# A change to a kernel

A Trainium2 kernel in raw Bass. Each change is traced through the code before it is run; then its result is given, and at the end why.

## The inputs

From the reference program:

~~~python
D_MODEL = 1024
BATCH = 1
SEQ = 256
DEPTH = 2
GRID_W = 64
CTX_LEN = 256
N_EVEN = (DEPTH + 1) // 2
N_ODD = DEPTH // 2
EPS = 1e-6
A_CH = D_MODEL // 2
CONV_K = 31
B_CH = D_MODEL // 2
B_HEADS = 8
B_HD = B_CH // B_HEADS
CHUNK = 128
IN_E = 2 * A_CH + 2 * B_CH
QK_NOPE = 128
QK_ROPE = 64
V_HD = 128
MLA_HEADS = D_MODEL // V_HD
Q_RANK = 384
KV_RANK = 256
IN_O = Q_RANK + KV_RANK + QK_ROPE
ROPE_AXIS = QK_ROPE // 2
ROPE_FREQS = ROPE_AXIS // 2
ROPE_BASE = 10000.0
Q_BLOCK = 128
ATTN_SCALE = (QK_NOPE + QK_ROPE) ** -0.5
D_FF = 2816
N_EXPERTS = 8
TOP_K = 2
D_EXPERT = 3584
DEPTH_2 = 1
HEAD_DIM = 64
ATTN_SCALE_2 = HEAD_DIM ** -0.5
SWA_HEADS = 8
SWA_KV_HEADS = 2
SWA_WINDOW = 128
SWA_Q = SWA_HEADS * HEAD_DIM
SWA_KV = SWA_KV_HEADS * HEAD_DIM
SSM_WIDTH = 512
SSM_GROUP = 16
SSM_GROUPS = SSM_WIDTH // SSM_GROUP
SSM_STATE = 64
DT_MIN = 0.001
DT_MAX = 0.1
MOBA_HEADS = 8
MOBA_KV_HEADS = 2
MOBA_BLOCK = 256
MOBA_TOPK = 3
MOBA_Q_CHUNK = 64
MOBA_Q = MOBA_HEADS * HEAD_DIM
def setup_inputs(seed=0):
    out = dict(first_inputs(seed))
    for name, value in second_inputs(seed + 1).items():
        if name != "x":
            out[name + "_2"] = value
    return out
def setup_inputs(seed=0):
    import zlib
    import numpy as np
    out = dict(_drawn_inputs(seed))
    spreads = {}
    factors = {'e_conv_b': 8.0,
     'e_ln_a_g': 7.093,
     'e_ln_a_b': 7.167,
     'e_ln_v_g': 8.0,
     'e_ln_v_b': 8.0,
     'e_b_s': 8.0,
     'o_g_q': 8.0,
     'o_g_kv': 8.0,
     'norm_mix_2': 5.911,
     'sinks_2': 77.425,
     'lam_re_2': 64.0,
     'lam_im_2': 37.52,
     'log_step_2': 39.384,
     'b_re_2': 52.28,
     'b_im_2': 53.024,
     'c_re_2': 52.872,
     'c_im_2': 51.68,
     'norm_ffn_2': 8.721,
     'norm_final_2': 22.541}
    for name, (base, spread) in spreads.items():
        noise = np.random.default_rng([zlib.crc32(name.encode()), seed]).standard_normal(out[name].shape)
        drawn = base * np.exp(spread * noise) if base else spread * noise
        out[name] = __import__('jax').numpy.asarray(drawn.astype(out[name].dtype))
    for name, factor in factors.items():
        out[name] = (out[name] * factor).astype(out[name].dtype)
    return out
~~~

## The kernel

This version passes the check below. Parts that the changes do not touch are left out, as marked.

~~~python
from contextlib import ExitStack
from types import SimpleNamespace
import numpy as np
import concourse.bass as bass
from concourse import mybir
F32 = mybir.dt.float32
I32 = mybir.dt.int32
ALU = mybir.AluOpType
ACT = mybir.ActivationFunctionType
AX = mybir.AxisListType.X
P = 128
D = 1024
T = 256
KT = D // P
DEPTH = 2
EPS = 1e-6
CONV_K = 31
PAD = CONV_K // 2
B_HEADS = 8
MLA_HEADS = 8
NOPE, ROPE, V_HD = 128, 64, 128
Q_RANK, KV_RANK = 384, 256
MLA_SCALE = (NOPE + ROPE) ** -0.5
D_FF = 2816
FT = D_FF // P
N_EXPERTS = 8
D_EXPERT = 3584
ET = D_EXPERT // P
HEAD = 64
SCALE2 = HEAD ** -0.5
N_HEADS2 = 16
SWA_WINDOW = 128
SSM_TILES = 16
SSM_L = 128
FF2 = 4096
SLOPES = 2.0 ** (-8.0 * np.arange(1, N_HEADS2 + 1) / N_HEADS2)
RING = 3
SLOT = 4096
CH_ADA0, CH_Z, CH_ADA1, CH_OUT0 = 0, 12, 16, 28
CH_UP, CH_DOWN, CH_KV, CH_Q, CH_UKV, CH_UQ, CH_WO = 30, 41, 47, 48, 49, 50, 52
N_FIRST = 54
TWO_PARTS = range(CH_UP, CH_DOWN)
UPS, DOWNS = D_EXPERT // 256, ET // 4
PER_EXPERT = UPS + DOWNS
C2_A, C2_B, C2_QA, C2_QM, C2_GATE, C2_SWA, C2_MOBA, C2_GLU, C2_SSM, C2_OUT, C2_FF1, C2_FF2 = (
    0, 1, 2, 3, 4, 10, 11, 12, 13, 14, 16, 24)
N_SECOND = 32
def parts(n):
    return 2 if n in TWO_PARTS else 1
def landed(n):
    return 16 * sum(parts(m) for m in range(n % RING, n + 1, RING))
def expert_landed(j):
    return 16 * sum(2 if m < UPS else 1 for m in range(j % RING, j + 1, RING))
FIRST_TOTAL = [landed(N_FIRST - RING + s) for s in range(RING)]
EXPERT_TOTAL = [expert_landed(PER_EXPERT - RING + s) for s in range(RING)]
def expert_chunk_ready(it, j):
    return FIRST_TOTAL[j % RING] + expert_landed(j) + it * EXPERT_TOTAL[j % RING]
def columns(sizes):
    at, out = 0, {}
    for name, n in sizes:
        out[name] = (at, at + n)
        at += n
    return out, at
CONST_COLS, N_CONST = columns([("ident", P), ("tri", P), ("iota", P), ("iota8", 8), ("swa_dist", 384),
                               ("moba_dist", 384), ("rot", ROPE), ("cos", T), ("sin", T)])
PARAM_COLS, N_PARAM = columns([("c", 16), ("norm_g", 32), ("b_ada", 96), ("final_g", 8), ("norm_mix", 8),
                               ("norm_ffn", 8), ("norm_final", 8), ("conv_b", 4), ("ln_a_g", 4),
                               ("ln_a_b", 4), ("d_skip", 4), ("g_q", 3), ("g_kv", 2), ("conv_w", 4 * CONV_K),
                               ("lam_re", 16), ("lam_im", 16), ("log_step", 16), ("sinks", 8),
                               ("router", KT * N_EXPERTS)])
FAR = 1e33
NORMS = [(KT, 2, True), (KT, 2, True), (KT, 2, True), (2, 2, False), (3, 1, False), (KT, 1, True),
         (KT, 1, False), (KT, 1, False), (KT, 1, False), (KT, 1, False)]
(N_MIX0, N_FFN0, N_MIX1, N_KV, N_Q, N_MOE, N_END1, N_MIX2, N_FFN2, N_END2) = range(10)
def tiles_before(n):
    return sum(kt for kt, _, _ in NORMS[:n])
def modulated_before(n):
    return sum(kt for kt, _, mod in NORMS[:n] if mod)
X_MIX0, X_FFN0, X_MIX1, X_MOE, X_MIX2, X_FFN2 = (KT * i for i in range(1, 7))
PROJ = ([(C2_A, "dup", 0, ("ka", 0)), (C2_A, "dup", 64, ("ka", 1)), (C2_A, "tok", 128, ("va", 0)),
# ... lines 81 to 83 left out
        + [(C2_QA, "feat", 128 * i, ("qa", i)) for i in range(4)]
        + [(C2_QM, "feat", 128 * i, ("qm", 2 + i)) for i in range(2)]
        + [(C2_QM, "dup", 256, ("km", 0)), (C2_QM, "dup", 320, ("km", 1)), (C2_QM, "tok", 384, ("vm", 0))]
        + [(C2_GATE + i // 4, "feat", 128 * (i % 4), ("gate", i)) for i in range(24)])
CHUNK_ITEMS = [[t for t, p in enumerate(PROJ) if p[0] == c] for c in range(C2_SWA)]
ROUNDS = 8
U_ITEM = {j: t for t, p in enumerate(PROJ) for j in range(4) if p[3] == ("u", j)}
def round_items(r):
    return CHUNK_ITEMS[C2_QA + r] if r < ROUNDS else []
SEMAPHORES = """small_in x_in w_in0 w_in1 w_in2 w2_in0 w2_in1 w2_in2 mixer_in dist_in ssm_in ones_ready silu_c
 ada_used mod_ready norm_sq norm_sum norm_std norm_scaled h_ready x_updated
 z_ready sig_ready pad_zero a_ready v_act v_var v_std v_ln u_act sgu_ready bo_ready conv_ready
 lna_sum lna_mean lna_centered lna_sq lna_std lna_scaled cat_ready mix_ready
 ffn_up ffn_silu ffn_free ffn_down
 lat_ready lat_sb rot_ready kpe_ready kn_ready kn_sb v_ready v_sb q_ready q_sb qr_ready
 s_ready m_ready exp_ready p_ready pt_ready pt_sb pv_ready o_sb wo_ready
 logits_ready htok_t htok_sb gap_ready gap_exp masks_ready rank_ready passes_ready
 select_ready gather_ready gather_sb up_ready up_silu h_free ht_ready ht_sb down_used ye_sb y_ready y_added
 ssm_theta ssm_theta2 ssm_sin ssm_f ssm_expanded e_ready bb_t bb_sb
 proj_ready proj_sb xs_ready xs_used hs_ready y_psum y_sb
 as_ready am_ready ae_ready ap_ready apt_ready apt_sb ao_ready ao_sb
 br_ready glu_sig br_free wout_ready ff1_ready ff1_relu ff1_free ff2_used out_stored diag_ready""".split()
def build(nc, A, out):
    with ExitStack() as ctx:
        def sb(name, *shape, dt=F32):
            return ctx.enter_context(nc.sbuf_tensor(name, list(shape), dt))
        S = SimpleNamespace(**{n: ctx.enter_context(nc.semaphore(n)) for n in SEMAPHORES})
        w_in = [S.w_in0, S.w_in1, S.w_in2]
        w2_in = [S.w2_in0, S.w2_in1, S.w2_in2]
        psum = ctx.enter_context(nc.psum_tensor("psum", [P, 8, 512], F32))
        def bank(b):
            return psum[:, b, :]
        def bank2(b):
            return psum[:, b, :].rearrange("p (s t) -> p s t", s=2)
        ring = sb("ring", P, RING, SLOT)
        X = sb("X", P, 2, KT, T)
        H = sb("H", P, 2, KT, T)
        const = sb("const", P, N_CONST)
        param = sb("param", P, N_PARAM)
        ones = sb("ones", P, P)
        mod = sb("mod", P, DEPTH, 48, 2)
        gain = sb("gain", P, 4, KT, 2)
        rstd = sb("rstd", P, 2, 512)
        silu_c = sb("silu_c", P, KT, 2)
        small = sb("small", P, 320)
        region = sb("region", P, 25600)
        def reg(at, *shape):
            n = int(np.prod(shape))
            v = region[:, at:at + n]
            if len(shape) == 2:
                v = v.rearrange("p (a b) -> p a b", a=shape[0])
            if len(shape) == 3:
                v = v.rearrange("p (a b c) -> p a b c", a=shape[0], b=shape[1])
            return v
        def cn(name):
            a, b = CONST_COLS[name]
            return const[:, a:b]
        def pr(name):
            a, b = PARAM_COLS[name]
            return param[:, a:b]
        ident = cn("ident")
        sq = reg(0, KT, 512)
        apad = reg(4096, 4, 2, T + 2 * PAD)
# ... lines 147 to 194 left out
        ff_h, ff_relu = reg(0, 32, T), reg(8192, 6, T)
        def sm(at, *shape):
            v = small[:, at:at + int(np.prod(shape))]
            if len(shape) == 2:
                v = v.rearrange("p (a b) -> p a b", a=shape[0])
            return v
        v_stats, v_mv, v_rs = sm(0, 4, 6), sm(24, 4, 2), sm(32, 4)
        row_max, neg_max, row_sum = sm(36, 4), sm(40, 4), sm(44, 4)
        logits, work8, eq8 = sm(48, 2, 8), sm(64, 2, 8), sm(80, 2, 8)
        first8, second8 = sm(96, 2, 8), sm(112, 2, 8)
        mask8, gate8, rank8 = sm(128, 2, 8), sm(144, 2, 8), sm(160, 2, 8)
        top1, top2, where1, gap, g1, g2 = (sm(176 + 2 * i, 2) for i in range(6))
        count8, most, passes_f = sm(188, 8), sm(196, 1), sm(197, 1)
        a_max, a_neg, a_sum, a_sink = sm(198, 2, 2), sm(202, 2, 2), sm(206, 2, 2), sm(210, 2, 2)
        sink8 = sm(214, 8)
        mag, f_re, f_im = sm(224, 16), sm(240, 16), sm(256, 16)
        sin1, cos1 = sm(272, 16), sm(288, 16)
        scr = sb("scr", P, 10, 16)
        passes = sb("passes", P, 1, dt=I32)
        block = ctx.enter_context(nc.Block())
        def slot(n, k=KT, width=None):
            v = ring[:, n % RING, :]
            width = width or SLOT // k
            return v[:, 0:k * width].rearrange("p (k n) -> p k n", k=k)
        def cols(w, c, n, rows=None):
            w = w if rows is None else w[rows[0]:rows[1], :]
            return w[:, bass.ds(c, n)].rearrange("(k p) n -> p k n", p=P)
        @block.sync
        def _(sp):
# ... lines 224 to 227 left out
            def put_in(n, dst, src):
                sp.dma_start(dst, src).then_inc(w_in[n % RING], 16)
            def ada(n, layer, c):
                put_in(n, slot(n), cols(A["w_ada"][layer], c, 512))
            for n in range(RING):
                ada(n, 0, 512 * n)
            with sp.Fori(1, 12 // RING) as i:
                for q in range(RING):
                    sp.wait_ge(S.ada_used, RING * i + q - RING + 1)
# ... lines 237 to 253 left out
            def up(n, c, w1, w3):
                put_in(n, slot(n)[:, :, 0:256], cols(w1, c, 256))
                put_in(n, slot(n)[:, :, 256:512], cols(w3, c, 256))
# ... lines 257 to 285 left out
            put_in(CH_WO + 1, slot(CH_WO + 1), cols(A["o_w_o"][0], 512, 512))
            def expert(e, it):
                for j in range(PER_EXPERT):
                    if j < RING:
                        sp.wait_ge(S.down_used, DOWNS * it + DOWNS + j - RING + 1)
                    elif j < UPS + RING:
                        sp.wait_ge(S.up_ready, UPS * it + j - RING + 1)
                    else:
                        sp.wait_ge(S.down_used, DOWNS * (it + 1) + j - RING - UPS + 1)
                    if j < UPS:
                        up(j, 256 * j, A["o_exp_w1"][0, e], A["o_exp_w3"][0, e])
                    else:
                        d = j - UPS
                        put_in(j, slot(j, 4, D), A["o_exp_w2"][0, e, 512 * d:512 * d + 512, :].rearrange(
                            "(k p) n -> p k n", p=P))
            with sp.Fori(0, N_EXPERTS) as e:
                expert(e, e)
            sp.wait_ge(S.passes_ready, 1)
            n_passes = sp.value_load(passes[0:1, 0:1], min_val=1, max_val=2)
            with sp.If(n_passes > 1):
                with sp.Fori(0, N_EXPERTS) as e:
                    expert(e, e + N_EXPERTS)
            def put_in2(n, dst, src):
                sp.dma_start(dst, src).then_inc(w2_in[n % RING], 16)
            w_in_cols = {C2_A: 512, C2_B: 1024, C2_QA: 0, C2_QM: 1536}
            sp.wait_ge(S.x_updated, X_MIX1 + 1)
            for n in range(C2_SWA):
                if n >= RING:
                    sp.wait_ge(S.proj_ready, CHUNK_ITEMS[n - RING][-1] + 1)
                put_in2(n, slot(n), cols(A["w_in_2"][0], w_in_cols.get(n, 2048 + 512 * (n - C2_GATE)), 512))
            for n, w in ((C2_SWA, "w_o_swa_2"), (C2_MOBA, "w_o_moba_2"), (C2_GLU, "w_glu_2"), (C2_SSM, "w_o_ssm_2")):
# ... lines 317 to 342 left out
        def _(pe):
            def group(dst, pairs):
                for i, (lhsT, rhs) in enumerate(pairs):
                    mm = pe.matmul(dst, lhsT, rhs, start=(i == 0), stop=(i == len(pairs) - 1))
                return mm
            def norm(n, squares):
                kt, sets, _ = NORMS[n]
                w = sets * T
                if n:
                    pe.wait_ge(S.norm_std, n)
                for k in range(kt):
                    pe.wait_ge(S.norm_sq, tiles_before(n) + k + 1)
                    mm = pe.matmul(bank(7)[:, 0:w], ones[:, :], squares[:, k, 0:w], start=(k == 0), stop=(k == kt - 1))
                mm.then_inc(S.norm_sum, 1)
            def h_tiles(n):
                pe.wait_ge(S.h_ready, tiles_before(n) + NORMS[n][0])
# ... lines 359 to 361 left out
            def ada(n, layer, j):
                for i in range(4):
                    mm = group(psum[:, layer, bass.ds(8 * j + 2 * i, 2)],
                               [(slot(n)[:, k, i * P:(i + 1) * P], silu_c[:, k, :]) for k in range(KT)])
                mm.then_inc(S.ada_used, 1)
# ... lines 367 to 429 left out
            def ffn_up(n, at, first):
                for i in range(2):
                    b = 2 * ((first + i) % 3)
                    pe.wait_ge(S.ffn_free, at + i + 1)
                    for w in range(2):
                        c = 256 * w + P * i
                        group(bank2(b + w), [(slot(n)[:, k, c:c + P], H[:, :, k, :]) for k in range(KT)]
                              ).then_inc(S.ffn_up, 1)
# ... lines 438 to 477 left out
            pe.wait_ge(S.lat_sb, 6)
            pe.matmul(psum[0:64, 2, 0:T], cn("rot")[0:64, :], k_pe[0:64, 0, :], start=True, stop=True).then_inc(S.rot_ready, 1)
            n = CH_UKV
            pe.wait_ge(w_in[n % RING], landed(n))
# ... lines 482 to 523 left out
            UNITS = 2 * MLA_HEADS
# ... lines 525 to 561 left out
            for t in range(2):
                mm = group(bank(0)[:, 8 * t:8 * t + 8], [(H[:, 0, k, t * P:(t + 1) * P],
                           pr("router").rearrange("p (k e) -> p k e", k=KT)[:, k, :]) for k in range(KT)])
            mm.then_inc(S.logits_ready, 1)
            for i in range(4):
                for j in range(4):
                    t, k = divmod(4 * i + j, KT)
                    mm = pe.transpose(psum[:, 1 + i, j * P:(j + 1) * P], H[:, 0, k, t * P:(t + 1) * P], ident)
                mm.then_inc(S.htok_t, 1)
            pe.wait_ge(S.masks_ready, 1)
            group(bank(5)[:, 0:8], [(cn("tri"), mask8[:, 0, :])])
            group(bank(5)[:, 8:16], [(cn("tri"), mask8[:, 1, :]), (ones[:, :], mask8[:, 0, :])])
            group(bank(5)[:, 16:24], [(ones[:, :], mask8[:, 0, :]), (ones[:, :], mask8[:, 1, :])]).then_inc(S.rank_ready, 1)
            def expert(it):
                pe.wait_ge(S.select_ready, it + 1)
                pe.wait_ge(S.y_added, 4 * it + 3)
                for b in range(2):
                    for j in range(4):
                        k = 4 * b + j
                        mm = group(psum[:, b, j * P:(j + 1) * P],
                                   [(h_tok[:, t, k * P:(k + 1) * P], pick[:, t, :]) for t in range(2)])
                    mm.then_inc(S.gather_ready, 1)
                for t in range(2):
                    mm = pe.transpose(psum[:, 4, t * P:(t + 1) * P], put[:, t, :], ident)
                mm.then_inc(S.gather_ready, 1)
                pe.wait_ge(S.gather_sb, 3 * it + 3)
                def turn(j):
                    pe.wait_ge(S.h_free, UPS * it + j + 3)
                    pe.wait_ge(S.ht_sb, UPS * it + j + 1)
                    for i in range(2):
                        mm = pe.transpose(psum[:, 4 + j % 2, i * P:(i + 1) * P], e_h[:, j % 2, i * P:(i + 1) * P], ident)
                    mm.then_inc(S.ht_ready, 1)
                for j in range(UPS):
                    pe.wait_ge(w_in[j % RING], expert_chunk_ready(it, j))
                    pe.wait_ge(S.h_free, UPS * it + j + 1)
                    group(bank(2 + j % 2), [(xg[:, k, :], slot(j)[:, k, :]) for k in range(KT)]).then_inc(S.up_ready, 1)
                    if j:
                        turn(j - 1)
                for d in range(DOWNS):
                    j = UPS + d
                    pe.wait_ge(w_in[j % RING], expert_chunk_ready(it, j))
                    if d == 1:
                        turn(UPS - 1)
                    pe.wait_ge(S.ht_sb, UPS * it + 2 * d + 4)
                    for half in range(2):
                        for k in range(4):
                            mm = pe.matmul(bank(6 + half), he_T[:, 4 * d + k, :], slot(j, 4, D)[:, k, half * 512:half * 512 + 512],
                                           start=(d == 0 and k == 0), stop=(d == DOWNS - 1 and k == 3))
                    mm.then_inc(S.down_used, 1)
                pe.wait_ge(S.ye_sb, 2 * it + 2)
                for b in range(4):
                    for j in range(2):
                        i = 2 * b + j
                        mm = pe.matmul(psum[:, b, j * T:(j + 1) * T], ye[:, i * P:(i + 1) * P], putT, start=True, stop=True)
                    mm.then_inc(S.y_ready, 1)
            pe.wait_ge(S.passes_ready, 1)
            pe.wait_ge(S.htok_sb, 4)
            n_passes = pe.value_load(passes[0:1, 0:1], min_val=1, max_val=2)
            with pe.Fori(0, n_passes) as ps:
                with pe.Fori(0, N_EXPERTS) as e:
                    expert(N_EXPERTS * ps + e)
            pe.wait_ge(S.x_updated, X_MOE)
            norm(N_END1, sq_moe)
            pe.wait_ge(S.ssm_expanded, 1)
            for i in range(8):
                if i >= 4:
                    pe.wait_ge(S.bb_sb, i - 3)
                for j in range(4):
                    v, k = divmod(4 * i + j, SSM_TILES)
                    mm = pe.transpose(psum[:, i % 4, j * P:(j + 1) * P], b_wide[:, v, k, :], ident)
# ... lines 632 to 652 left out
            def state_input(r):
                j = r // 2
                pe.wait_ge(S.proj_sb, U_ITEM[j] + 1)
                if r:
                    pe.wait_ge(S.xs_used, r)
                for v in range(2):
                    for i in range(2):
                        mm = pe.matmul(psum[:, 4 + v, i * T:(i + 1) * T], bb_T[:, v, 2 * r + i, :], u_T[:, j, :],
                                       start=True, stop=True)
                mm.then_inc(S.xs_ready, 1)
            def state_output(j):
                pe.wait_ge(S.hs_ready, 4 * (j + 1))
                pe.wait_ge(S.diag_ready, 1)
                if j:
                    pe.wait_ge(S.y_sb, j)
                pe.wait_ge(S.ao_sb, 2 * j + 1)
                pairs = [(c_wide[v][:, 4 * j + i, :], ssm_h[:, v, i, :]) for i in range(4) for v in range(2)]
                group(bank(3)[:, T:2 * T], pairs + [(diag_d[:, j, :], u_T[:, j, :])]).then_inc(S.y_psum, 1)
            def head_parts(a):
                q, k, v = (qa, ka, va) if a < 8 else (qm, km, vm)
                lo = 64 * (a % 2)
                return q[:, (a % 8) // 2, :], k, v, slice(lo, lo + 64), (a % 8) // 4
            def scores(a):
                q, k, _, rows, g = head_parts(a)
                if a >= 2:
                    pe.wait_ge(S.am_ready, a - 1)
                pe.matmul(bank(a % 2)[:, 0:P], q[rows, 0:P], k[rows, g, 0:P], start=True, stop=True)
                pe.matmul(bank(a % 2)[:, P:P + T], q[rows, P:T], k[rows, g, :], start=True, stop=True).then_inc(S.as_ready, 1)
            def turn2(a):
                pe.wait_ge(S.ap_ready, a + 1)
                if a:
                    pe.wait_ge(S.apt_sb, a)
                for i in range(3):
                    mm = pe.transpose(psum[:, 2, i * P:(i + 1) * P], p2[:, a % 2, i * P:(i + 1) * P], ident)
                mm.then_inc(S.apt_ready, 1)
            def values(a):
                _, _, v, rows, g = head_parts(a)
                pe.wait_ge(S.apt_sb, a + 1)
                if a >= 2 and a % 2 == 0:
                    pe.wait_ge(S.ao_sb, a // 2)
                    pe.wait_ge(S.y_sb, (a // 2 + 1) // 2)
                w = [v[:, i, g * HEAD:(g + 1) * HEAD] for i in range(2)]
                pt = [pT2[:, a % 2, i * P:(i + 1) * P] for i in range(3)]
                group(psum[rows, 3, 0:P], [(w[0], pt[0])])
                group(psum[rows, 3, P:T], [(w[0], pt[1]), (w[1], pt[2])]).then_inc(S.ao_ready, 1)
# ... lines 698 to 722 left out
            def branch(n, first, src, order):
                pe.wait_ge(w2_in[n % RING], 16 * (n // RING + 1))
                w = slot(n, 4, D)
                for i, tile in enumerate(order):
                    g = first + i
                    if g >= 8:
                        pe.wait_ge(S.br_free, g - 7)
                    group(bank(g % 8)[:, 0:T], [(w[:, k, tile * P:(tile + 1) * P], src[:, k, :]) for k in range(4)]
                          ).then_inc(S.br_ready, 1)
# ... lines 732 to 750 left out
            def ff1(n, at):
                for i in range(4):
                    pe.wait_ge(S.ff1_free, at + i + 1)
                    group(bank((4 * (n - C2_FF1) + i) % 6)[:, 0:T],
                          [(slot(n)[:, k, i * P:(i + 1) * P], H[:, 0, k, :]) for k in range(KT)]).then_inc(S.ff1_ready, 1)
# ... lines 756 to 766 left out
            def ff2(n, d, start, stop):
                for i in range(8):
                    for k in range(4):
                        mm = pe.matmul(bank(i)[:, 0:T], slot(n, 4, D)[:, k, i * P:(i + 1) * P],
                                       ff_h[:, bass.ds(4 * d + k, 1), :].rearrange("p a t -> p (a t)"),
                                       start=(start and k == 0), stop=(stop and k == 3))
                mm.then_inc(S.ff2_used, 1)
# ... lines 774 to 785 left out
        def norm_place(n):
            return {N_MIX0: (0, 0), N_FFN0: (0, 24), N_MIX1: (1, 0), N_MOE: (1, 24)}[n]
        @block.scalar
        def _(act):
            def norm(n, src, squares, ready, dim):
                kt, sets, _ = NORMS[n]
                w = sets * T
                for k in range(kt):
                    ready(k)
                    act.activation(squares[:, k, 0:w].rearrange("p (s t) -> p s t", s=sets), src[:, 0:sets, k, :], ACT.Square
                                   ).then_inc(S.norm_sq, 1)
                act.wait_ge(S.norm_sum, n + 1)
                act.activation(rstd[:, n % 2, 0:w], bank(7)[:, 0:w], ACT.Sqrt, bias=EPS, scale=1.0 / dim).then_inc(S.norm_std, 1)
            def shift(n):
                kt, sets, _ = NORMS[n]
                layer, at = norm_place(n)
                for k in range(kt):
                    act.wait_ge(S.norm_scaled, modulated_before(n) + k + 1)
                    for s in range(sets):
                        a = act.activation(H[:, s, k, :], H[:, s, k, :], ACT.Identity, bias=mod[:, layer, at + k, s:s + 1])
                    a.then_inc(S.h_ready, 1)
            def updated(base):
                return lambda k: act.wait_ge(S.x_updated, base + k + 1)
            def turned_over(k):
                if k == 0:
                    act.drain()
# ... lines 812 to 846 left out
            def ffn_silu(at, i):
                act.wait_ge(S.ffn_up, 2 * at + 1)
                act.activation(ffn_s[:, i % 3, :], bank(2 * (i % 3)), ACT.Silu).then_inc(S.ffn_silu, 1)
# ... lines 850 to 872 left out
            UNITS = 2 * MLA_HEADS
# ... lines 874 to 893 left out
            for i in range(4):
                act.wait_ge(S.htok_t, i + 1)
                act.activation(h_tok[:, i // 2, 512 * (i % 2):512 * (i % 2) + 512], bank(1 + i), ACT.Copy).then_inc(S.htok_sb, 1)
            act.wait_ge(S.gap_ready, 1)
            act.activation(g2, gap, ACT.Exp).then_inc(S.gap_exp, 1)
            def expert(it):
                for b in range(2):
                    act.wait_ge(S.gather_ready, 3 * it + b + 1)
                    act.activation(xg[:, 4 * b:4 * b + 4, :].rearrange("p k s -> p (k s)"), bank(b), ACT.Copy).then_inc(S.gather_sb, 1)
                act.wait_ge(S.gather_ready, 3 * it + 3)
                act.activation(putT, bank(4)[:, 0:T], ACT.Copy).then_inc(S.gather_sb, 1)
                for j in range(UPS + 1):
                    if j < UPS:
                        act.wait_ge(S.up_ready, UPS * it + j + 1)
                        act.activation(e_silu[:, j % 2, :], bank(2 + j % 2)[:, 0:256], ACT.Silu).then_inc(S.up_silu, 1)
                    if j:
                        act.wait_ge(S.ht_ready, UPS * it + j + 2)
                        act.activation(he_T[:, 2 * j - 2:2 * j, :].rearrange("p k s -> p (k s)"),
                                       bank(4 + (j - 1) % 2)[:, 0:256], ACT.Copy).then_inc(S.ht_sb, 1)
                act.wait_ge(S.down_used, DOWNS * (it + 2))
                act.activation(ye[:, 0:512], bank(6), ACT.Copy).then_inc(S.ye_sb, 1)
            act.wait_ge(S.passes_ready, 1)
            n_passes = act.value_load(passes[0:1, 0:1], min_val=1, max_val=2)
            with act.Fori(0, n_passes) as ps:
                with act.Fori(0, N_EXPERTS) as e:
                    expert(N_EXPERTS * ps + e)
            norm(N_END1, X, sq_moe, updated(X_MIX1), D)
            for i in range(8):
                act.wait_ge(S.bb_t, i + 1)
                v, k = divmod(4 * i, SSM_TILES)
                a = act.activation(bb_T[:, v, k:k + 4, :].rearrange("p k s -> p (k s)"), bank(i % 4), ACT.Copy)
                a.then_inc(S.bb_sb, 1)
            norm(N_MIX2, X, sq_moe, lambda k: act.wait_ge(S.h_ready, tiles_before(N_END1) + k + 1), D)
            places = {"ka": ka, "va": va, "u": u_T, "qa": qa, "qm": qm, "km": km, "vm": vm, "gate": gates}
            def take(t):
                _, kind, _, (name, i) = PROJ[t]
                act.wait_ge(S.proj_ready, t + 1)
                src = bank(6 + t % 2)[:, 0:T]
                if kind == "tok":
                    a = act.activation(places[name].rearrange("p a b -> p (a b)"), src, ACT.Copy)
                else:
                    a = act.activation(places[name][:, i, :], src, ACT.Sigmoid if name == "gate" else ACT.Copy)
                a.then_inc(S.proj_sb, 1)
            def soft(a):
                act.wait_ge(S.am_ready, a + 1)
                for i, (lo, hi) in enumerate(((0, P), (P, 384))):
                    x = act.activation(p2[:, a % 2, lo:hi], p2[:, a % 2, lo:hi], ACT.Exp, bias=a_neg[:, a % 2, i:i + 1],
                                       scale=SCALE2, accum_out=a_sum[:, a % 2, i:i + 1])
                if a < 8:
                    x = act.activation(a_sink[:, a % 2, :], a_neg[:, a % 2, :], ACT.Exp, bias=pr("sinks")[:, a:a + 1])
                x.then_inc(S.ae_ready, 1)
            def take_turned(a):
                act.wait_ge(S.apt_ready, a + 1)
                if a >= 2:
                    act.wait_ge(S.ao_ready, a - 1)
                act.activation(pT2[:, a % 2, :], bank(2)[:, 0:384], ACT.Copy).then_inc(S.apt_sb, 1)
# ... lines 950 to 981 left out
            def relu(at, i):
                act.wait_ge(S.ff1_ready, at + 1)
                act.activation(ff_relu[:, i % 6, :], bank(i % 6)[:, 0:T], ACT.Relu).then_inc(S.ff1_relu, 1)
# ... lines 985 to 991 left out
        def _(dve):
            def norm(n, src, dst, g, signal):
                kt, sets, _ = NORMS[n]
                dve.wait_ge(S.norm_std, n + 1)
                r = rstd[:, n % 2, 0:sets * T]
                dve.reciprocal(r, r)
                dve.drain()
                for k in range(kt):
                    for s in range(sets):
                        i = dve.scalar_tensor_tensor(dst[:, s, k, :], src[:, s, k, :], g(k, s), r[:, s * T:(s + 1) * T],
                                                     ALU.mult, ALU.mult)
                    i.then_inc(signal, 1)
            def modulated(n):
                layer, at = norm_place(n)
                norm(n, X, H, lambda k, s: gain[:, 2 * layer + at // 24, k, s:s + 1], S.norm_scaled)
            def column(name):
                return lambda k, s: pr(name)[:, k:k + 1]
            def add_gated(dst_tile, ready, count, b, layer, at, sets):
                dve.wait_ge(ready, count)
                for s in range(sets):
                    x = X[:, s, dst_tile, :]
                    i = dve.scalar_tensor_tensor(x, bank2(b)[:, s, :], mod[:, layer, at + dst_tile, s:s + 1], x, ALU.mult, ALU.add)
                i.then_inc(S.x_updated, 1)
            def modulation(layer):
                dve.wait_ge(S.ada_used, 12 * (layer + 1))
                b = pr("b_ada")[:, 48 * layer:48 * layer + 48]
                dve.tensor_tensor(mod[:, layer, :, :], psum[:, layer, 0:96].rearrange("p (v s) -> p v s", s=2),
                                  b.unsqueeze(2).broadcast_to([P, 48, 2]), ALU.add).then_inc(S.mod_ready, 1)
                dve.drain()
                for w in range(2):
                    i = 2 * layer + w
                    g = pr("norm_g")[:, 8 * i:8 * i + 8]
                    dve.scalar_tensor_tensor(gain[:, i, :, :], mod[:, layer, 24 * w + 8:24 * w + 16, :], 1.0,
                                             g.unsqueeze(2).broadcast_to([P, KT, 2]), ALU.add, ALU.mult)
                dve.drain()
            dve.memset(ones[:, :], 1.0).then_inc(S.ones_ready, 1)
            dve.sem_inc(S.ffn_free, 3)
            dve.sem_inc(S.h_free, 2)
# ... lines 1030 to 1046 left out
            dve.drain()
            dve.tensor_scalar(sc[2], sc[4], 3.1415925, -3.1415925, ALU.min, ALU.max).then_inc(S.ssm_theta2, 1)
            dve.wait_ge(S.ssm_sin, 2)
            dve.tensor_tensor(sc[5], sc[3], sc[3], ALU.mult)
# ... lines 1051 to 1094 left out
            dve.drain()
            dve.tensor_tensor(vln, vln, ln_v_b.unsqueeze(1).broadcast_to([P, 4, 512]), ALU.add).then_inc(S.v_ln, 4)
            taps = pr("conv_w").rearrange("p (i k) -> p i k", i=4)
            conv = [cat[:, i, :].rearrange("p (s t) -> p s t", s=2) for i in range(4)]
# ... lines 1099 to 1119 left out
            for i in range(4):
                dve.tensor_tensor(cat[:, i, :], cat[:, i, :], rstd[:, 1, :], ALU.subtract).then_inc(S.lna_centered, 1)
            dve.wait_ge(S.lna_std, 1)
            dve.reciprocal(rstd[:, 0, :], rstd[:, 0, :])
# ... lines 1124 to 1129 left out
            def ffn_product(at, i):
                dve.wait_ge(S.ffn_silu, at + 1)
                dve.wait_ge(S.ffn_up, 2 * at + 2)
                dve.tensor_tensor(ffn_h[:, bass.ds(at, 1), :].rearrange("p a t -> p (a t)"), ffn_s[:, i % 3, :],
                                  bank(2 * (i % 3) + 1), ALU.mult).then_inc(S.ffn_free, 1)
# ... lines 1135 to 1160 left out
            UNITS = 2 * MLA_HEADS
            for u in range(UNITS + 1):
                if u < UNITS:
# ... lines 1164 to 1166 left out
                    dve.drain()
                    dve.tensor_scalar(neg_max[:, c], row_max[:, c], -MLA_SCALE, None, ALU.mult).then_inc(S.m_ready, 1)
                if u:
                    v = u - 1
# ... lines 1171 to 1173 left out
                    dve.drain()
                    dve.tensor_scalar(probs[:, v % 3, :], probs[:, v % 3, :], row_sum[:, c], None, ALU.mult).then_inc(S.p_ready, 1)
            for i in range(KT):
                add_gated(i, S.wo_ready, i + 1, i, 1, 16, 1)
            modulated(N_MOE)
            iota8 = cn("iota8").unsqueeze(1).broadcast_to([P, 2, 8])
            def wide(col):
                return col.unsqueeze(2).broadcast_to([P, 2, 8])
            def choose(values, top, chosen):
# ... lines 1183 to 1187 left out
                dve.drain()
                dve.tensor_reduce(where1, eq8, AX, ALU.min)
                dve.drain()
                dve.tensor_scalar(where1, where1, 8.0, None, ALU.add)
                dve.drain()
                dve.tensor_tensor(chosen, iota8, wide(where1), ALU.is_equal)
                dve.drain()
            dve.wait_ge(S.logits_ready, 1)
            dve.tensor_copy(logits, bank(0)[:, 0:16].rearrange("p (t e) -> p t e", t=2))
            dve.drain()
            choose(logits, top1, first8)
            dve.scalar_tensor_tensor(work8, first8, -1e30, logits, ALU.mult, ALU.add)
            dve.drain()
            choose(work8, top2, second8)
            dve.tensor_tensor(mask8, first8, second8, ALU.add)
            dve.tensor_tensor(gap, top2, top1, ALU.subtract).then_inc(S.gap_ready, 1)
            dve.drain()
            dve.sem_inc(S.masks_ready, 1)
            dve.wait_ge(S.gap_exp, 1)
            dve.tensor_scalar(g1, g2, 1.0, None, ALU.add)
            dve.drain()
            dve.reciprocal(g1, g1)
            dve.drain()
            dve.tensor_tensor(g2, g2, g1, ALU.mult)
            dve.drain()
            dve.tensor_tensor(gate8, first8, wide(g1), ALU.mult)
            dve.tensor_tensor(work8, second8, wide(g2), ALU.mult)
            dve.drain()
            dve.tensor_tensor(gate8, gate8, work8, ALU.add)
            dve.wait_ge(S.rank_ready, 1)
            dve.tensor_copy(rank8, bank(5)[:, 0:16].rearrange("p (t e) -> p t e", t=2))
            dve.tensor_reduce(most, bank(5)[:, 16:24], AX, ALU.max)
            dve.drain()
            dve.tensor_scalar(passes_f, most, float(P), 1.0, ALU.is_gt, ALU.add)
            dve.drain()
            dve.tensor_copy(passes[:, :], passes_f).then_inc(S.passes_ready, 1)
            dve.memset(y_T, 0.0)
            for j in range(4):
                x = dve.tensor_scalar(diag_d[:, j, :], ident, pr("d_skip")[:, j:j + 1], None, ALU.mult)
            x.then_inc(S.diag_ready, 1)
            dve.tensor_scalar(sink8, pr("sinks"), 1.0 / SCALE2, None, ALU.mult)
            dve.wait_ge(S.passes_ready, 1)
            dve.drain()
            def expert(it, e):
                for t in range(2):
                    rank, m, g = (v[:, t, bass.ds(e, 1)] for v in (rank8, mask8, gate8))
                    dve.tensor_scalar(pick[:, t, :], cn("iota"), rank, m, ALU.is_equal, ALU.mult)
                    x = dve.tensor_scalar(put[:, t, :], cn("iota"), rank, g, ALU.is_equal, ALU.mult)
                x.then_inc(S.select_ready, 1)
                for j in range(UPS):
                    dve.wait_ge(S.up_silu, UPS * it + j + 1)
                    dve.wait_ge(S.ht_ready, UPS * it + j + 1)
                    dve.tensor_tensor(e_h[:, j % 2, :], e_silu[:, j % 2, :], bank(2 + j % 2)[:, 256:512], ALU.mult
                                      ).then_inc(S.h_free, 1)
                dve.wait_ge(S.down_used, DOWNS * (it + 2))
                dve.tensor_copy(ye[:, 512:1024], bank(7)).then_inc(S.ye_sb, 1)
                for b in range(4):
                    dve.wait_ge(S.y_ready, 4 * it + b + 1)
                    dve.tensor_tensor(y_T[:, 2 * b:2 * b + 2, :], y_T[:, 2 * b:2 * b + 2, :], bank2(b), ALU.add).then_inc(S.y_added, 1)
            n_passes = dve.value_load(passes[0:1, 0:1], min_val=1, max_val=2)
            with dve.Fori(0, n_passes) as ps:
                with dve.Fori(0, N_EXPERTS) as e:
                    expert(N_EXPERTS * ps + e, e)
                dve.drain()
                dve.tensor_scalar(rank8, rank8, float(P), None, ALU.subtract)
                dve.drain()
            for i in range(KT):
                x = X[:, 0, i, :]
                dve.scalar_tensor_tensor(x, y_T[:, i, :], mod[:, 1, 40 + i, 0:1], x, ALU.mult, ALU.add).then_inc(S.x_updated, 1)
            norm(N_END1, X, X, column("final_g"), S.h_ready)
            norm(N_MIX2, X, H, column("norm_mix"), S.h_ready)
            def turns(tab, r, chunks):
                t = tab[:, 2 * r:2 * r + 2, :]
                return t.unsqueeze(2).broadcast_to([P, 2, 2, SSM_L]) if chunks else t
            def by_chunk(v):
                return v.rearrange("p i (c t) -> p i c t", c=2)
            def state_drive(r):
# ... lines 1265 to 1275 left out
                dve.drain()
                dve.tensor_tensor(ssm_w[:, 1], ssm_t[:, 0], ssm_t[:, 1], ALU.subtract)
                dve.drain()
            def state_scan(r, c):
                at = slice(c * SSM_L, (c + 1) * SSM_L)
                tiles = [(2 * r + i) % 4 for i in range(2)]
                for i in range(2):
                    decay = mag[:, 2 * r + i:2 * r + i + 1].broadcast_to([P, SSM_L])
                    for v in range(2):
                        w = ssm_w[:, v, i, at]
# ... lines 1286 to 1319 left out
            def normalised(a):
                s = a % 2
                dve.wait_ge(S.ae_ready, a + 1)
                if a < 8:
                    dve.tensor_tensor(a_sum[:, s, :], a_sum[:, s, :], a_sink[:, s, :], ALU.add)
                    dve.drain()
                dve.reciprocal(a_sum[:, s, :], a_sum[:, s, :])
                dve.drain()
                dve.tensor_scalar(p2[:, s, 0:P], p2[:, s, 0:P], a_sum[:, s, 0:1], None, ALU.mult)
                dve.tensor_scalar(p2[:, s, P:384], p2[:, s, P:384], a_sum[:, s, 1:2], None, ALU.mult).then_inc(S.ap_ready, 1)
            dve.wait_ge(S.e_ready, 1)
            for r in range(ROUNDS + 1):
# ... lines 1332 to 1347 left out
            def add_branch(g, gate0):
                i = g % 8
                dve.wait_ge(S.br_ready, g + 1)
                dve.tensor_tensor(mix_t[:, i % 2, :], bank(i)[:, 0:T], gates[:, gate0 + i, :], ALU.mult)
                dve.drain()
                dve.tensor_tensor(mixed[:, i, :], mixed[:, i, :], mix_t[:, i % 2, :], ALU.add).then_inc(S.br_free, 1)
# ... lines 1354 to 1361 left out
            def add_bank(i, ready, count):
                dve.wait_ge(ready, count)
                dve.tensor_tensor(X[:, 0, i, :], X[:, 0, i, :], bank(i)[:, 0:T], ALU.add).then_inc(S.x_updated, 1)
# ... lines 1365 to 1367 left out
            def squared(at, i):
                dve.wait_ge(S.ff1_relu, at + 1)
                dve.tensor_tensor(ff_h[:, bass.ds(at, 1), :].rearrange("p a t -> p (a t)"), ff_relu[:, i % 6, :],
                                  bank(i % 6)[:, 0:T], ALU.mult).then_inc(S.ff1_free, 1)
# ... lines 1372 to 1431 left out
_WEIGHTS = ["w_ada", "e_w_in", "e_w_out", "e_ffn_w1", "e_ffn_w3", "e_ffn_w2", "o_w_in", "o_w_uq", "o_w_ukv", "o_w_o",
# ... lines 1433 to 1437 left out
    def put(name, v):
        a, _ = CONST_COLS[name]
        out[0:v.shape[0], a:a + v.shape[1]] = v
# ... lines 1441 to 1461 left out
    def tiles(a):
        return np.asarray(a).reshape(-1, P).T
    def states(a):
        a = np.asarray(a)
        a = a.reshape((16, 2, 64) + a.shape[2:])
        return np.moveaxis(a, 0, 2).reshape((P, 16) + a.shape[3:])
# ... lines 1468 to 1488 left out
def kernel(**inputs):
# ... lines 1490 to 1495 left out
    for name, value in given.items():
        a = np.ascontiguousarray(value)
        arrays[f"in_{name}"] = a
        A[name] = nc.dram_tensor(f"in_{name}", a.shape, mybir.dt.from_np(a.dtype), kind="ExternalInput").ap()
    out = nc.dram_tensor("out", (P, KT * T), F32, kind="ExternalOutput").ap()
# ... lines 1501 to 1504 left out
~~~

## The check

Each version is built for the chip and then run in the instruction-level simulator with its race detector on. The run must end, and the outputs must be finite and agree with the reference within bounds. A version can fail by a data race, a semaphore race, a deadlock, NaN or inf, wrong values, a read of memory that it has not written, or a refusal by the build. The simulator fills memory that was never written with NaN and refuses most reads of bytes that still belong to an earlier tile.

## Change 1, to the kernel above

~~~diff
--- before.py
+++ after.py
@@ -26,6 +26,8 @@
 N_EXPERTS = 8
 D_EXPERT = 3584
 ET = D_EXPERT // P
+SPARE = 2 * T // (P + 1)
+N_ITEMS = N_EXPERTS + SPARE
 HEAD = 64
 SCALE2 = HEAD ** -0.5
 N_HEADS2 = 16
@@ -97,7 +99,7 @@
  ffn_up ffn_silu ffn_free ffn_down
  lat_ready lat_sb rot_ready kpe_ready kn_ready kn_sb v_ready v_sb q_ready q_sb qr_ready
  s_ready m_ready exp_ready p_ready pt_ready pt_sb pv_ready o_sb wo_ready
- logits_ready htok_t htok_sb gap_ready gap_exp masks_ready rank_ready passes_ready
+ logits_ready htok_t htok_sb gap_ready gap_exp masks_ready rank_ready items_ready
  select_ready gather_ready gather_sb up_ready up_silu h_free ht_ready ht_sb down_used ye_sb y_ready y_added
  ssm_theta ssm_theta2 ssm_sin ssm_f ssm_expanded e_ready bb_t bb_sb
  proj_ready proj_sb xs_ready xs_used hs_ready y_psum y_sb
@@ -125,7 +127,7 @@
         gain = sb("gain", P, 4, KT, 2)
         rstd = sb("rstd", P, 2, 512)
         silu_c = sb("silu_c", P, KT, 2)
-        small = sb("small", P, 320)
+        small = sb("small", P, 400)
         region = sb("region", P, 25600)
         def reg(at, *shape):
             n = int(np.prod(shape))
@@ -204,13 +206,15 @@
         first8, second8 = sm(96, 2, 8), sm(112, 2, 8)
         mask8, gate8, rank8 = sm(128, 2, 8), sm(144, 2, 8), sm(160, 2, 8)
         top1, top2, where1, gap, g1, g2 = (sm(176 + 2 * i, 2) for i in range(6))
-        count8, most, passes_f = sm(188, 8), sm(196, 1), sm(197, 1)
+        over8, place8 = sm(188, 8), sm(304, 8)
+        chosen_f = sm(312, 4)
+        item_rank, item_mask, item_gate = (sm(316 + 22 * i, 2, N_ITEMS) for i in range(3))
         a_max, a_neg, a_sum, a_sink = sm(198, 2, 2), sm(202, 2, 2), sm(206, 2, 2), sm(210, 2, 2)
         sink8 = sm(214, 8)
         mag, f_re, f_im = sm(224, 16), sm(240, 16), sm(256, 16)
         sin1, cos1 = sm(272, 16), sm(288, 16)
         scr = sb("scr", P, 10, 16)
-        passes = sb("passes", P, 1, dt=I32)
+        item_list = sb("item_list", P, 4, dt=I32)
         block = ctx.enter_context(nc.Block())
         def slot(n, k=KT, width=None):
             v = ring[:, n % RING, :]
@@ -300,11 +304,12 @@
                             "(k p) n -> p k n", p=P))
             with sp.Fori(0, N_EXPERTS) as e:
                 expert(e, e)
-            sp.wait_ge(S.passes_ready, 1)
-            n_passes = sp.value_load(passes[0:1, 0:1], min_val=1, max_val=2)
-            with sp.If(n_passes > 1):
-                with sp.Fori(0, N_EXPERTS) as e:
-                    expert(e, e + N_EXPERTS)
+            sp.wait_ge(S.items_ready, 1)
+            n_items = sp.value_load(item_list[0:1, 3:4], min_val=N_EXPERTS, max_val=N_ITEMS)
+            for s in range(SPARE):
+                with sp.If(n_items > N_EXPERTS + s):
+                    e = sp.value_load(item_list[0:1, s:s + 1], min_val=0, max_val=N_EXPERTS - 1)
+                    expert(e, N_EXPERTS + s)
             def put_in2(n, dst, src):
                 sp.dma_start(dst, src).then_inc(w2_in[n % RING], 16)
             w_in_cols = {C2_A: 512, C2_B: 1024, C2_QA: 0, C2_QM: 1536}
@@ -614,12 +619,11 @@
                         i = 2 * b + j
                         mm = pe.matmul(psum[:, b, j * T:(j + 1) * T], ye[:, i * P:(i + 1) * P], putT, start=True, stop=True)
                     mm.then_inc(S.y_ready, 1)
-            pe.wait_ge(S.passes_ready, 1)
+            pe.wait_ge(S.items_ready, 1)
             pe.wait_ge(S.htok_sb, 4)
-            n_passes = pe.value_load(passes[0:1, 0:1], min_val=1, max_val=2)
-            with pe.Fori(0, n_passes) as ps:
-                with pe.Fori(0, N_EXPERTS) as e:
-                    expert(N_EXPERTS * ps + e)
+            n_items = pe.value_load(item_list[0:1, 3:4], min_val=N_EXPERTS, max_val=N_ITEMS)
+            with pe.Fori(0, n_items) as it:
+                expert(it)
             pe.wait_ge(S.x_updated, X_MOE)
             norm(N_END1, sq_moe)
             pe.wait_ge(S.ssm_expanded, 1)
@@ -912,11 +916,10 @@
                                        bank(4 + (j - 1) % 2)[:, 0:256], ACT.Copy).then_inc(S.ht_sb, 1)
                 act.wait_ge(S.down_used, DOWNS * (it + 2))
                 act.activation(ye[:, 0:512], bank(6), ACT.Copy).then_inc(S.ye_sb, 1)
-            act.wait_ge(S.passes_ready, 1)
-            n_passes = act.value_load(passes[0:1, 0:1], min_val=1, max_val=2)
-            with act.Fori(0, n_passes) as ps:
-                with act.Fori(0, N_EXPERTS) as e:
-                    expert(N_EXPERTS * ps + e)
+            act.wait_ge(S.items_ready, 1)
+            n_items = act.value_load(item_list[0:1, 3:4], min_val=N_EXPERTS, max_val=N_ITEMS)
+            with act.Fori(0, n_items) as it:
+                expert(it)
             norm(N_END1, X, sq_moe, updated(X_MIX1), D)
             for i in range(8):
                 act.wait_ge(S.bb_t, i + 1)
@@ -1216,21 +1219,37 @@
             dve.tensor_tensor(gate8, gate8, work8, ALU.add)
             dve.wait_ge(S.rank_ready, 1)
             dve.tensor_copy(rank8, bank(5)[:, 0:16].rearrange("p (t e) -> p t e", t=2))
-            dve.tensor_reduce(most, bank(5)[:, 16:24], AX, ALU.max)
-            dve.drain()
-            dve.tensor_scalar(passes_f, most, float(P), 1.0, ALU.is_gt, ALU.add)
-            dve.drain()
-            dve.tensor_copy(passes[:, :], passes_f).then_inc(S.passes_ready, 1)
+            dve.tensor_scalar(over8, bank(5)[:, 16:24], float(P), None, ALU.is_gt)
+            dve.drain()
+            dve.tensor_tensor_scan(place8, ones[:, 0:8], over8, 0.0, ALU.mult, ALU.add)
+            for table, own in ((item_rank, rank8), (item_mask, mask8), (item_gate, gate8)):
+                dve.tensor_copy(table[:, :, 0:N_EXPERTS], own)
+            dve.drain()
+            dve.tensor_scalar(chosen_f[:, 3:4], place8[:, 7:8], float(N_EXPERTS), None, ALU.add)
+            for s in range(SPARE):
+                dve.scalar_tensor_tensor(eq8[:, 0, :], place8, float(s + 1), over8, ALU.is_equal, ALU.mult)
+                dve.drain()
+                dve.tensor_tensor(eq8[:, 1, :], eq8[:, 0, :], cn("iota8"), ALU.mult)
+                dve.drain()
+                dve.tensor_reduce(chosen_f[:, s:s + 1], eq8[:, 1, :], AX, ALU.add)
+                for table, own in ((item_rank, rank8), (item_mask, mask8), (item_gate, gate8)):
+                    dve.drain()
+                    dve.tensor_tensor(work8, own, eq8[:, 0:1, :].broadcast_to([P, 2, 8]), ALU.mult)
+                    dve.drain()
+                    dve.tensor_reduce(table[:, :, N_EXPERTS + s], work8, AX, ALU.add)
+                dve.drain()
+            dve.tensor_scalar(item_rank[:, :, N_EXPERTS:], item_rank[:, :, N_EXPERTS:], float(P), None, ALU.subtract)
+            dve.tensor_copy(item_list[:, :], chosen_f).then_inc(S.items_ready, 1)
             dve.memset(y_T, 0.0)
             for j in range(4):
                 x = dve.tensor_scalar(diag_d[:, j, :], ident, pr("d_skip")[:, j:j + 1], None, ALU.mult)
             x.then_inc(S.diag_ready, 1)
             dve.tensor_scalar(sink8, pr("sinks"), 1.0 / SCALE2, None, ALU.mult)
-            dve.wait_ge(S.passes_ready, 1)
-            dve.drain()
-            def expert(it, e):
+            dve.wait_ge(S.items_ready, 1)
+            dve.drain()
+            def expert(it):
                 for t in range(2):
-                    rank, m, g = (v[:, t, bass.ds(e, 1)] for v in (rank8, mask8, gate8))
+                    rank, m, g = (v[:, t, bass.ds(it, 1)] for v in (item_rank, item_mask, item_gate))
                     dve.tensor_scalar(pick[:, t, :], cn("iota"), rank, m, ALU.is_equal, ALU.mult)
                     x = dve.tensor_scalar(put[:, t, :], cn("iota"), rank, g, ALU.is_equal, ALU.mult)
                 x.then_inc(S.select_ready, 1)
@@ -1244,13 +1263,9 @@
                 for b in range(4):
                     dve.wait_ge(S.y_ready, 4 * it + b + 1)
                     dve.tensor_tensor(y_T[:, 2 * b:2 * b + 2, :], y_T[:, 2 * b:2 * b + 2, :], bank2(b), ALU.add).then_inc(S.y_added, 1)
-            n_passes = dve.value_load(passes[0:1, 0:1], min_val=1, max_val=2)
-            with dve.Fori(0, n_passes) as ps:
-                with dve.Fori(0, N_EXPERTS) as e:
-                    expert(N_EXPERTS * ps + e, e)
-                dve.drain()
-                dve.tensor_scalar(rank8, rank8, float(P), None, ALU.subtract)
-                dve.drain()
+            n_items = dve.value_load(item_list[0:1, 3:4], min_val=N_EXPERTS, max_val=N_ITEMS)
+            with dve.Fori(0, n_items) as it:
+                expert(it)
             for i in range(KT):
                 x = X[:, 0, i, :]
                 dve.scalar_tensor_tensor(x, y_T[:, i, :], mod[:, 1, 40 + i, 0:1], x, ALU.mult, ALU.add).then_inc(S.x_updated, 1)
~~~

### Trace

1. Hunks in order.
 - Constants: `SPARE = 2 * T // (P + 1)`, `N_ITEMS`.
 - Semaphores: `passes_ready` becomes `items_ready`.
 - `small` grows from 320 to 400 columns. New views are `over8`, `place8`, `chosen_f` and `item_rank/mask/gate`; `item_list` [P,4] int32 replaces `passes`.
 - SP: a second sweep over all experts becomes up to three `If` blocks, each loading an expert index.
 - PE and ACT: nested `Fori` becomes one `Fori(0, n_items)`.
 - DVE: the pass count becomes a scan plus three selected table columns.
 - DVE loop: one `Fori` over `it`; the two drains and the `rank8` subtract at the end of each pass are deleted.

2. Sizes. SPARE = 512 // 129 = 3 and N_ITEMS = 11. Top-2 over 256 tokens gives 512 assignments. Four experts above 128 would need 516, so three spares suffice, and no count exceeds 256, so one spare per expert is enough. Views: `cos1` ends at 304, `place8` is 304–312, `chosen_f` 312–316, and the tables start at 316, 338 and 360, ending at 382, below 400. `over8` at 188–196 stays below `a_max` at 198. The growth is 83 words per partition, 332 bytes. The printed tensors total 50245 words, 200980 bytes, against about 208 KiB usable, so space closes.

3. The scan. Does it give an inclusive count? With `ones` as multiplier and `over8` added, state is state*1 + over. For over = 0,1,0,0,1,0,0,0, `place8` is 0,1,1,1,2,2,2,2. At s=0, `place8 == 1` times `over8` leaves only expert 1; s=1 leaves expert 4; s=2 leaves nothing, with index 0 and mask 0. `chosen_f[:, 3:4]` is 8+2 = 10. `item_list` becomes [1,4,0,10], inside every declared bound. The values of `iota8` are in left-out constant lines; `choose` compares it with a minimum plus 8, which is consistent with 0..7.

4. Operand shapes. `eq8[:, 0:1, :]` is [P,1,8] broadcast to [P,2,8]; the reduce writes `table[:, :, N_EXPERTS + s]`, [P,2] at step 11. Inputs all start at partition 0, so the quadrant warning for Vector inputs does not apply. `bank(5)[:, 16:24]` is the only PSUM input of the `over8` op. These operands are legal.

5. Order inside the table build. `gate8` and `rank8` are written, `over8` follows, then a drain, then the copies. `place8` is written by the scan and drained before the count and the first selection. In each s: `eq8[:,0]` drain, `eq8[:,1]` drain, reduce; then drain, `work8`, drain, reduce for each table, and a final drain. Thus `work8` is not rewritten under an earlier reduce, nor `eq8` under the last product. After s=2 the drain precedes the subtract and `item_list` copy. `items_ready` is on that copy; DVE itself waits and drains before the tables become scalars. Every new read in this block has an explicit drain in front.

6. Item arithmetic. Items 0–7 use the original ranks; ranks at 128 and above match no `iota` column. Spare items use rank minus 128, the same shift as the deleted second pass. Skipped experts would have contributed zeros. Values agree.

7. SP against PE. PER_EXPERT = 14+7 = 21, divisible by RING = 3, so chunk j keeps its slot for every item. SP item 8 issues 21 chunks with `it = 8`, and PE's `it = 8` waits on `FIRST_TOTAL + expert_landed(j) + 8*EXPERT_TOTAL`. Items 9 and 10 continue alike. SP runs the first s blocks with `n_items > 8+s`, exactly the items PE runs. Does SP block PE? The eight fixed items precede `items_ready`, as before, and the ready increment needs no weight chunk. No cycle.

8. Item-to-item DVE accumulation. Is the read of `y_T` in item 1 ordered after item 0's write? Item 0's adds increment `y_added`; PE waits `y_added` at `4 * it + 3` before item 1, needing 7 (the first 3 being supplied at start in left-out lines, as the passing version requires at it=0). PE later increments `y_ready`, on which DVE waits. That route through PE orders them. `pick` and `put` reuse is ordered through `y_ready` as well.

9. What went with the removed block? Formerly the pass ended `dve.drain()`, `rank8` subtract, `dve.drain()`, and then the loop left. Now the last instructions are `dve.tensor_tensor(y_T[:, 2 * b:2 * b + 2, :], ...)` for b=0..3 with `.then_inc(S.y_added, 1)`, and the next instruction on the queue is `dve.scalar_tensor_tensor(x, y_T[:, i, :], ...)`.

10. Is anything between them? The waits on `y_ready` concern PE matmuls that preceded each add, not the adds. `y_added` is waited on only by PE at the next item, which does not exist after the last. The post-loop loop over i has no wait. So i=0 reads `y_T[:, 0]` written by b=0, and i=6 and i=7 read tiles written by b=3, with neither drain nor semaphore. The last back edge is a sequencer branch; the Trainium skill says sequencer-only instructions do not wait for engine completion.

11. Does queue order close it? The Trainium skill's Vector page says the flush after a DVE op does not make a same-engine read-after-write safe, and measured stale values without a semaphore. It also says one intervening DVE op removed the staleness in those measurements; here three ops lie between b=0 and i=0, and six between b=3 and i=6. That makes stale data unlikely on silicon, yet is not an ordering edge for a race detector. The printed kernel puts a drain or a semaphore route on its other DVE read-after-writes, for instance between `mix_t` and `mixed`.

12. Later reads: `norm(N_END1, ...)` on X goes through ACT's `x_updated` wait and `norm_std`, so X is ordered. PE's bank reuse after the loop also waits `x_updated`, which follows DVE's last PSUM reads.

13. Weighing. Arithmetic, indices, SP balance and space hold. The one unclosed access is the read of `y_T` after the loop, whose drains left with the pass-end code; it occurs on every run, whatever `n_items` is. The forecast is a data race on `y_T`. The remaining doubt is whether the `Fori` exit itself drains, or the detector accepts several intervening DVE ops as order.

Verdict before the run: it fails with a data race (chance of passing: 35 in 100).

### Result

The version failed with a data race.

~~~text
RaceCondition: Single-core race (core 0)
READ(region) without proper synchronization with prior op WRITE(region) which is DVE instruction #678, but this READ is only synchronized with DVE instructions through #677.
Prior Instruction I-6377 : DVE TensorTensor wait:S[y_ready]>=R[DVE_tmp_6374] out=[dt.float32@region_set+9472:[[25600, 128], [1, 512]]] in=[dt.float32@region_set+9472:[[25600, 128], [1, 512]], dt.float32@psum_set:[[4096, 128], [1, 512]]] op=AluOpType.add  update:S[y_added]++1
Current Instruction I-6392 : DVE TensorScalarPtr out=[dt.float32@X_set:[[4096, 128], [1, 256]]] in=[dt.float32@region_set+9472:[[25600, 128], [1, 256]], dt.float32@mod_set+176:[[192, 128], [1, 1]], dt.float32@X_set:[[4096, 128], [1, 256]]] op0=AluOpType.mult reverse0=False op1=AluOpType.add reverse1=False apply_transpose=False is_tensor_scalar_addr=False is_scalar_tensor_tensor=True is_tensor_tensor_scan=False negate_second_output=False  update:S[x_updated]++1
~~~

## Trying a fix

Steps 9 to 11 found this. In the message #678 is the `y_T` add that writes 512 words at `region` 9472; the unguarded READ at the same offset is I-6392, `scalar_tensor_tensor`, ordered only through #677. One `dve.drain()` after the loop replaces the removed pass-end drains.

~~~diff
--- before.py
+++ after.py
@@ -1267,4 +1267,5 @@
             with dve.Fori(0, n_items) as it:
                 expert(it)
+            dve.drain()
             for i in range(KT):
                 x = X[:, 0, i, :]
~~~

The drain stands after the last item's four adds and before all eight reads of `y_T`, so it orders every pair, not only the reported one. It adds no semaphore count and no space. Between items the route through `y_added` and `y_ready` already holds. The remaining risk is a fault that the early stop hid, in the values of the spare items or in later code; the trace's arithmetic makes that small. Chance of passing: 91 in 100.

The patched version passed the check.

The run confirms the cause: with `dve.drain()` after the loop the race is gone, and no hidden fault showed; the patched version was not run on a chip. The patch cures the fault, because the adds finish before any of the reads begins. A wait on `y_added` would also order them, but its count depends on `n_items`.

## Why change 1 failed

Deciding rule: the checker wants a drain or a semaphore route between dependent Vector instructions, even on one engine. The message shows this, and the Trainium skill's Vector page likewise says the pipeline flush does not make such a read safe. Before the change, the drains around the `rank8` subtract gave that order on leaving the pass loop.

On a chip (not run), that page measured one intervening Vector instruction as enough to remove stale reads. Three adds stand before I-6392 and six reads before the i = 6 one, so stale data is unlikely.

The trace in hindsight. The forecast was right. Steps 9 and 10 decided it, and the pair they name at i = 0 is the reported one. The count of intervening instructions in step 11 holds on a recount.

The result settles both doubts of step 13: the exit of `Fori` gives no drain that the checker credits, and intervening instructions are not an order to it. Step 3 leaned on left-out lines for the values of `iota8`, and step 8 for the initial three increments of `y_added`.

To carry over. When a rewrite deletes work at the end of a loop together with its drains, list each buffer that the loop's last instructions write and that the same engine reads next, in another turn or after the loop, and find the drain or semaphore wait that still stands between them.
